# A change to a kernel

A Trainium2 kernel in Tile for eight cores. Each change is traced through the code before it is run; then its result is given, and at the end why.

## The inputs

From the reference program:

~~~python
D_MODEL = 1024
BATCH = 1
SEQ = 1024
DEPTH = 1
A_HEADS = 4
A_HEAD_DIM = 64
A_WIDTH = A_HEADS * A_HEAD_DIM
IDX_HEADS = 4
IDX_DIM = 64
TOPK_MAX = 256
B_GROUPS = 4
B_WIDTH = 256
B_GROUP_DIM = B_WIDTH // B_GROUPS
CHUNK = 128
C_HEADS = 4
C_HEAD_DIM = 32
C_V_DIM = 2 * C_HEAD_DIM
C_WIDTH = C_HEADS * C_V_DIM
N_BRANCH = 3
D_FF = 4 * D_MODEL
Q_BLOCK = 128
EPS = 1e-6
NEG = -1e30
IN_SIZES = (
    A_WIDTH, A_WIDTH, A_WIDTH,
    IDX_HEADS * IDX_DIM, IDX_DIM, IDX_HEADS,
    2 * B_WIDTH,
    C_HEADS * 2 * C_HEAD_DIM,
    C_HEADS * 2 * C_HEAD_DIM,
    C_WIDTH,
    N_BRANCH * D_MODEL,
)
N_IN = sum(IN_SIZES)
kernel_name = "hybrid_dsa_gmlp_diffattn_gated"
_first_inputs = setup_float32
_narrow_inputs = setup_float32
~~~

The reference program's inputs, by name, type and shape, before any split over the cores:

~~~text
x: bfloat16 [1, 1024, 1024]
attn_norm_g: bfloat16 [1, 1024]
w_in: bfloat16 [1, 1024, 5444]
idx_k_norm_g: bfloat16 [1, 64]
idx_k_norm_b: bfloat16 [1, 64]
sgu_norm_g: bfloat16 [1, 256]
sgu_norm_b: bfloat16 [1, 256]
sgu_w_s: bfloat16 [1, 4, 128, 128]
sgu_b_s: bfloat16 [1, 4, 128]
diff_lambda: bfloat16 [1, 4, 32]
diff_subln_g: bfloat16 [1, 64]
w_branch_a: bfloat16 [1, 256, 1024]
w_branch_b: bfloat16 [1, 256, 1024]
w_branch_c: bfloat16 [1, 256, 1024]
w_out: bfloat16 [1, 1024, 1024]
mlp_norm_g: bfloat16 [1, 1024]
w_ff1: bfloat16 [1, 1024, 4096]
w_ff2: bfloat16 [1, 4096, 1024]
final_norm_g: bfloat16 [1024]
~~~

## The kernel

This version passes the check below.

~~~python
import math
import numpy as np
import ml_dtypes
import concourse.bass as bass
import concourse.tile as tile
from concourse import mybir
from concourse.libnrt import PhysicalAddress, get_dma_mask_from_physical, logical_to_physical_core_id
from concourse.masks import make_identity
F32 = mybir.dt.float32
F16 = mybir.dt.float16
BF = mybir.dt.bfloat16
I16 = mybir.dt.int16
AF = mybir.ActivationFunctionType
OP = mybir.AluOpType
AX = mybir.AxisListType
ALL = [list(range(8))]
EPS = 1e-6
NEGV = -(2.0 ** 100)
UT, UK = 2.0 ** 60, 2.0 ** 80
def input_shard_spec():
    return {
        "x": (None, ("core_a", "core_b", "hbm"), None),
        "w_ff1": (None, None, "hbm"),
        "w_ff2": (None, None, "hbm"),
        "final_norm_g": ("hbm",),
    }
def kernel(tc, ins, outs):
    nc = tc.nc
    V, A, G, PE, SY = nc.vector, nc.scalar, nc.gpsimd, nc.tensor, nc.sync
    pos = np.arange(1024)
    cap_t = np.where(pos[None, :] <= pos[:, None], 16256.0, -16256.0)
    cap_d = nc.inline_tensor(cap_t.astype(ml_dtypes.bfloat16), name="cap_tbl")
    p = np.arange(128)
    tri_t = np.concatenate([np.where(p[None, :] <= p[:, None], 0.0, NEGV), np.where(p[None, :] >= p[:, None], 0.0, NEGV)], axis=1)
    tri_d = nc.inline_tensor(tri_t.astype(ml_dtypes.bfloat16), name="tri_tbl")
    from contextlib import ExitStack
    es = ExitStack()
    cp = es.enter_context(tc.tile_pool(name="cp", bufs=1))
    wp = es.enter_context(tc.tile_pool(name="wp", bufs=12))
    sp = es.enter_context(tc.tile_pool(name="sp", bufs=3))
    st = es.enter_context(tc.tile_pool(name="st", bufs=4))
    ps = es.enter_context(tc.psum_pool(name="ps", bufs=2))
    def after(ld, target):
        tc.add_manual_dep(ld.ins, target.ins.name, mybir.DependencyInfo(mybir.DependencyClass.Sync, mybir.DependencyReason.DATA), reason="order of loads")
    w_in = ins["w_in"][0]
    loads = []
    def ld(dst, src):
        i = SY.dma_start(out=dst, in_=src)
        loads.append(i)
        return i
    def throttle(n):
        if len(loads) > n:
            after(loads[-1], loads[-1 - n])
    def wt():
        return wp.tile([128, 8, 512], BF, name="w", tag="w")
    def wcols(t, o, a, b):
        return ld(t[:, :, o:o + b - a], w_in[:, a:b].rearrange("(k p) n -> p k n", p=128))
    xt = cp.tile([128, 1024], BF, name="xt")
    ld(xt[:], ins["x"][0])
    g12 = cp.tile([16, 128], BF, name="g12")
    ld(g12[0:8, :], ins["attn_norm_g"][0].rearrange("(k p) -> k p", p=128))
    ld(g12[8:16, :], ins["mlp_norm_g"][0].rearrange("(k p) -> k p", p=128))
    w_idx = wt()
    wcols(w_idx, 0, 768, 1092)
    w_qk = wt()
    wcols(w_qk, 0, 1604, 2116)
    kgb = cp.tile([128, 2], BF, name="kgb")
    for i in range(2):
        ld(kgb[64 * i:64 * i + 64, 0:1], ins["idx_k_norm_g"].rearrange("a d -> d a"))
        ld(kgb[64 * i:64 * i + 64, 1:2], ins["idx_k_norm_b"].rearrange("a d -> d a"))
    w_cv = wt()
    wcols(w_cv, 0, 2116, 2372)
    pid = SY.partition_id()
    tri = cp.tile([128, 2, 128], BF, name="tri")
    ld(tri[:], tri_d[:].rearrange("p (a b) -> p a b", a=2))
    wsg = cp.tile([128, 4, 128], BF, name="wsg")
    ld(wsg[:], ins["sgu_w_s"][0].rearrange("g t s -> t g s"))
    cap = sp.tile([128, 1024], BF, name="cap", tag="capeqn", bufs=1)
    ika = cp.tile([128, 8, 128], F16, name="ika")
    cr = cp.tile([128, 8, 128], F16, name="cr")
    yr = cp.tile([128, 8, 64], F16, name="yr")
    kva = sp.tile([128, 8, 520], F16, name="kva", tag="kva", bufs=1)
    hTa = [wp.tile([128, 8, 4, 128], F16, name="w", tag="w") for _ in range(2)]
    gs = wp.tile([128, 8, 3, 128], F16, name="w", tag="w")
    gt = cp.tile([128, 8, 384], F16, name="gt")
    gtb = gt[:].rearrange("p r (c t) -> p (r c) t", c=3)
    es.enter_context(tc.manual_schedule(engines={mybir.EngineType.PE, mybir.EngineType.Activation, mybir.EngineType.DVE, mybir.EngineType.Pool, mybir.EngineType.SP}))
    ecc = ExitStack()
    cc = ecc.enter_context(tc.collective(replica_groups=ALL, shared_outs=[ika[:], cr[:], yr[:], kva[:], hTa[0][:], hTa[1][:], gt[:]], sems=7))
    warm = cp.tile([128, 512], BF, name="warm")
    V.memset(warm[:], 0.5)
    kqT = cp.tile([128, 2, 8, 128], F16, name="kqT")
    qT = cp.tile([128, 4, 128], F16, name="qT")
    mpad = cp.tile([128, 8, 34], F16, name="mpad")
    G.memset(mpad[:], 0.0)
    G.memset(gs[:, 0, 0, 0:2], 0.0)
    wa0 = st.tile([128, 1], F32, name="wa0")
    A.activation(wa0[:], warm[:, 0:1], AF.Square)
    mhalf = cp.tile([128, 4], F32, name="mhalf")
    G.memset(mhalf[:], -0.5)
    idb = cp.tile([128, 128], BF, name="idb")
    make_identity(nc, idb[:])
    idf = cp.tile([128, 128], F16, name="idf")
    make_identity(nc, idf[:])
    ones = cp.tile([128, 1024], BF, name="ones")
    vaug = cp.tile([128, 8, 65], F16, name="vaug")
    kvm = cp.tile([128, 520], F16, name="kvm")
    def warmup(n, tag="O"):
        pw = ps.tile([128, 512], F32, name="pw", tag=tag)
        for _ in range(n):
            PE.matmul(pw[:], warm[:, 0:128], warm[:], start=True, stop=True)
    warmup(6)
    def rstd_of(ss, n, mul):
        m = st.tile([128, n], F32, name="rs_m", tag=f"rs_m{n}")
        V.tensor_scalar(m[:], ss, mul, EPS, OP.mult, OP.add)
        r = st.tile([128, n], F32, name="rs_r", tag=f"rs_r{n}")
        G.tensor_tensor(r[:], m[:], mhalf[:, 0:n], OP.pow)
        return r
    def rstd_two(s):
        m = st.tile([128, 1], F32, name="rs_m", tag="rs_m1")
        V.tensor_scalar(m[:], s[:, 0:1], s[:, 1:2], EPS, OP.add, OP.add)
        r = st.tile([128, 1], F32, name="rs_r", tag="rs_r1")
        G.tensor_tensor(r[:], m[:], mhalf[:, 0:1], OP.pow)
        return r
    def transpose4(src, ident, dt):
        t = ps.tile([128, 4, 128], dt, name="tp", tag="T")
        for k in range(4):
            PE.transpose(t[:, k, :], src[:, k * 128:(k + 1) * 128], ident[:])
        return t
    def bcast(ap, shape):
        return ap.to_broadcast(shape)
    j1 = sp.tile([128, 1024], BF, name="j1", tag="junk", bufs=1)
    s1 = st.tile([128, 2], F32, name="s1")
    A.activation(j1[:, 0:512], xt[:, 0:512], AF.Square, scale=1.0 / 32, accum_out=s1[:, 0:1])
    V.scalar_tensor_tensor(j1[:, 512:1024], xt[:, 512:1024], 1.0 / 1024, xt[:, 512:1024], OP.mult, OP.mult, accum_out=s1[:, 1:2])
    r1 = rstd_two(s1)
    tg = ps.tile([128, 16], BF, name="tg", tag="T")
    PE.transpose(tg[:], g12[:], idb[0:16, 0:16])
    gT = cp.tile([128, 16], F32, name="gT")
    A.copy(gT[:], tg[:])
    warmup(3)
    xh = sp.tile([128, 1024], F16, name="xh", tag="junk", bufs=1)
    V.tensor_scalar(xh[:], xt[:], r1[:], None, OP.mult)
    hT = cp.tile([128, 8, 128], F16, name="hT")
    th = [ps.tile([128, 5, 128], F16, name="th", tag="T") for _ in range(2)]
    for k in (5, 6, 7):
        PE.transpose(th[1][:, k - 5, :], xh[:, k * 128:(k + 1) * 128], idf[:])
    for k in range(5):
        PE.transpose(th[0][:, k, :], xh[:, k * 128:(k + 1) * 128], idf[:])
    for k in (5, 6, 7):
        A.activation(hT[:, k, :], th[1][:, k - 5, :], AF.Copy, scale=gT[:, k:k + 1])
    for a, b in ((0, 3), (3, 5)):
        V.tensor_tensor(hT[:, a:b, :], th[0][:, a:b, :], bcast(gT[:, a:b].unsqueeze(2), [128, b - a, 128]), OP.mult)
    pik = ps.tile([128, 512], F32, name="pik", tag="O")
    for k in range(8):
        PE.matmul(pik[:, 0:68], hT[:, k, :], w_idx[:, k, 256:324], start=(k == 0), stop=(k == 7))
    bst = st.tile([128, 6], F32, name="bst")
    V.bn_stats(bst[:], pik[:, 0:64])
    mv = st.tile([128, 2], F32, name="mv")
    V.bn_aggr(mv[:], bst[:])
    rk = rstd_of(mv[:, 1:2], 1, 1.0)
    piq = ps.tile([128, 512], F32, name="piq", tag="O")
    for c in range(2):
        for k in range(8):
            PE.matmul(piq[:, c * 128:c * 128 + 128], w_idx[:, k, c * 128:c * 128 + 128], hT[:, k, :], start=(k == 0), stop=(k == 7))
    qiT = cp.tile([128, 2, 128], F16, name="qiT")
    A.activation(qiT[:].rearrange("p c t -> p (c t)"), piq[:, 0:256], AF.Copy, scale=2.0 ** -6)
    kn = sp.tile([128, 2, 64], F16, name="kn", bufs=1)
    i_kn = V.tensor_scalar(kn[:], bcast(pik[:, 0:64].unsqueeze(1), [128, 2, 64]), mv[:, 0:1], rk[:], OP.subtract, OP.mult)
    tk = ps.tile([128, 128], F16, name="tk", tag="T")
    PE.transpose(tk[:], kn[:].rearrange("p a d -> p (a d)"), idf[:])
    pc = ps.tile([128, 512], F32, name="pc", tag="O")
    for k in range(8):
        PE.matmul(pc[:], hT[:, k, :], w_qk[:, k, :], start=(k == 0), stop=(k == 7))
    ikm = cp.tile([128, 128], F16, name="ikm")
    i_ikm = V.tensor_scalar(ikm[:], tk[:], kgb[:, 0:1], kgb[:, 1:2], OP.mult, OP.add)
    inc = cc.remote_dma_broadcast_einops(ika[:], ikm[:], remote_sem=cc.sems[0], repeat="R p f -> S p R f")
    cc.wait_inc(cc.sems[0], inc, acquire=[ika[:]])
    G.memset(kqT[:], 0.0)
    G.memset(kqT[32:34, 1, :, :], 256.0)
    G.memset(qT[:], 0.0)
    wi = cp.tile([128, 4], F32, name="wi")
    V.tensor_copy(wi[:], pik[:, 64:68])
    wa_ = st.tile([128, 1], F32, name="wa_")
    V.tensor_reduce(wa_[:], wi[:], AX.X, OP.max, apply_absolute_value=True)
    V.tensor_scalar(wa_[:], wa_[:], 1e-30, None, OP.max)
    wr_ = st.tile([128, 1], F32, name="wr_")
    V.reciprocal(wr_[:], wa_[:])
    V.tensor_scalar(wi[:], wi[:], wr_[:], None, OP.mult)
    dw = cp.tile([128, 4, 128], F16, name="dw")
    for h in range(4):
        i_dw = V.tensor_scalar(dw[:, h, :], idf[:], wi[:, h:h + 1], None, OP.mult)
    am2_ = st.tile([128, 2], F32, name="am2_")
    def dots(dst, h, n):
        b0 = 64 * (h % 2)
        PE.matmul(dst, qiT[b0:b0 + 64, h // 2, :], ika[b0:b0 + 64, 4 * n:4 * n + 4, :].rearrange("p r t -> p (r t)"), start=True, stop=True)
    rl = [[sp.tile([128, 2, 512], F16, name="rl", bufs=4) for _ in range(2)] for _ in range(2)]
    def wsum(n):
        psc = ps.tile([128, 512], F32, name="psc", tag="O")
        for h in range(4):
            PE.matmul(psc[:], dw[:, h, :], rl[n][h // 2][:, h % 2, :], start=(h == 0), stop=(h == 3))
        return psc
    pd = [ps.tile([128, 2, 512], F32, name="pd", tag="S") for _ in range(2)]
    for hp in range(2):
        for j in range(2):
            dots(pd[hp][:, j, :], 2 * hp + j, 0)
    pdt = [ps.tile([128, 512], F32, name="pdt", tag="T") for _ in range(2)]
    for j in range(2):
        dots(pdt[j][:], j, 1)
    i_r = A.activation(rl[0][1][:], pd[1][:], AF.Relu)
    A.activation(rl[1][0][:, 0, :], pdt[0][:], AF.Relu)
    pcv = ps.tile([128, 512], F32, name="pcv", tag="O")
    for k in range(8):
        PE.matmul(pcv[:, 0:256], hT[:, k, :], w_cv[:, k, 0:256], start=(k == 0), stop=(k == 7))
    cs = cp.tile([128, 8, 128], F16, name="cs")
    V.tensor_copy(cs[:, :, 0:32], pc[:, 0:256].rearrange("p (m d) -> p m d", m=8))
    V.tensor_copy(cs[:, :, 32:64], pc[:, 256:512].rearrange("p (m d) -> p m d", m=8))
    for c in range(2):
        i_cs = A.copy(cs[:, c:8:2, 64:128], pcv[:, 0:256].rearrange("p (m d) -> p m d", m=4))
    inc = cc.remote_dma_broadcast_einops(cr[:], cs[:], remote_sem=cc.sems[1], rearrange="R P S F -> S P R F")
    cc.wait_inc(cc.sems[1], inc, acquire=[cr[:]])
    after(ld(cap[:], cap_d[bass.ds(pid * 128, 128), :]), i_ikm)
    w_gs = wt()
    after(ld(w_gs[:, :, 0:384], w_in[:, bass.ds(pid * 384 + 2372, 384)].rearrange("(k p) n -> p k n", p=128)), i_ikm)
    fgr = cp.tile([1, 512], BF, name="fgr")
    ld(fgr[:], ins["final_norm_g"][:].partition_broadcast(1))
    fg = cp.tile([128, 512], BF, name="fg")
    bs4 = cp.tile([4, 128], BF, name="bs4")
    ld(bs4[:], ins["sgu_b_s"][0])
    dl = cp.tile([128, 4, 32], BF, name="dl")
    ld(dl[:], ins["diff_lambda"][0].partition_broadcast(128))
    w_uv = wt()
    aq_ = ld(w_uv[:, 0:4, :], w_in[0:512, 1092:1604].rearrange("(k p) n -> p k n", p=128))
    ld(w_uv[:, 4:8, :], w_in[512:1024, 1092:1604].rearrange("(k p) n -> p k n", p=128))
    w_aq = wt()
    wcols(w_aq, 0, 0, 512)
    w_av = wt()
    wcols(w_av, 0, 512, 768)
    vgb = cp.tile([128, 2, 256], BF, name="vgb")
    ld(vgb[:, 0, :], ins["sgu_norm_g"][0].partition_broadcast(128))
    ld(vgb[:, 1, :], ins["sgu_norm_b"][0].partition_broadcast(128))
    slg = cp.tile([128, 1], BF, name="slg")
    for i in range(2):
        ld(slg[i * 64:(i + 1) * 64, :], ins["diff_subln_g"].rearrange("a d -> d a"))
    big = []
    def big_ld(dst, src, ahead=3):
        k = dst.shape[1] // 2
        for i in range(2):
            big.append(ld(dst[:, i * k:i * k + k], src[:, i * k:i * k + k]))
            if len(big) > ahead:
                after(big[-1], big[-1 - ahead])
    def ld_br(nm):
        t = wt()
        v = t[:, 0:4, :].rearrange("p (k n) c -> p k (n c)", k=2)
        big_ld(v, ins[nm][0].rearrange("(k p) n -> p k n", p=128))
        w_br.append(v)
    w_br = []
    ld_br("w_branch_b")
    ld_br("w_branch_c")
    ld_br("w_branch_a")
    w_o = []
    for i in range(2):
        t = wt()
        big_ld(t[:], ins["w_out"][0][:, 512 * i:512 * (i + 1)].rearrange("(k p) n -> p k n", p=128))
        w_o.append(t)
    w1, w2 = [], []
    for i in range(4):
        t = wt()
        big_ld(t[:], ins["w_ff1"][0][:, 512 * i:512 * (i + 1)].rearrange("(k p) n -> p k n", p=128), 2)
        w1.append(t)
    for i in range(4):
        t = wt()
        big_ld(t[:], ins["w_ff2"][0][1024 * i:1024 * (i + 1), :].rearrange("(k p) n -> p k n", p=128), 2)
        w2.append(t)
    V.tensor_scalar(rl[0][0][:], pd[0][:], 0.0, None, OP.max)
    pd3 = ps.tile([128, 2, 512], F32, name="pd", tag="S")
    for j in range(2):
        dots(pd3[:, j, :], 2 + j, 1)
    A.activation(rl[1][0][:, 1, :], pdt[1][:], AF.Relu)
    sc0 = wsum(0)
    V.tensor_scalar(rl[1][1][:], pd3[:], 0.0, None, OP.max)
    V.tensor_reduce(am2_[:, 0:1], sc0[:], AX.X, OP.max, apply_absolute_value=True)
    sc1 = wsum(1)
    V.tensor_reduce(am2_[:, 1:2], sc1[:], AX.X, OP.max, apply_absolute_value=True)
    tq = ps.tile([64, 8, 128], F16, name="tq", tag="T")
    for r in range(8):
        PE.transpose(tq[:, r, :], cr[:, r, 0:64], idf[:])
    warmup(4, "T")
    for a in range(0, 8, 4):
        for c in range(2):
            i_kq = A.copy(kqT[0:32, c, a:a + 4, :], tq[32 * c:32 * c + 32, a:a + 4, :])
            if not a and not c:
                after(aq_, i_kq)
    qcT, kcT = kqT[:, 0, :, :], kqT[:, 1, :, :]
    am = st.tile([128, 1], F32, name="am")
    V.tensor_scalar(am[:], am2_[:, 0:1], am2_[:, 1:2], 1e-30, OP.max, OP.max)
    V.tensor_scalar(am[:], am[:], 1.0 / 16000, None, OP.mult)
    ar = st.tile([128, 1], F32, name="ar")
    V.reciprocal(ar[:], am[:])
    key = cp.tile([128, 1024], I16, name="key")
    for n, sc in ((0, sc0), (1, sc1)):
        V.scalar_tensor_tensor(key[:, 512 * n:512 * n + 512], sc[:], ar[:], cap[:, 512 * n:512 * n + 512], OP.mult, OP.min)
    for i in range(2):
        inc = cc.remote_dma_broadcast_einops(hTa[i][:].rearrange("p r a b -> p r (a b)"), hT[:, 4 * i:4 * i + 4, :].rearrange("p a b -> p (a b)"), remote_sem=cc.sems[4 + i], repeat="R p f -> S p R f")
        cc.wait_inc(cc.sems[4 + i], inc, acquire=[hTa[i][:]])
    G.memset(vaug[:, :, 64:65], 1.0)
    G.memset(kvm[:, 256:520], 1.0)
    G.tensor_copy(vaug[:, :, 0:64], cr[:, :, 64:128])
    G.memset(ones[:], 1.0)
    mxc = cp.tile([128, 8], F32, name="mxc")
    Sx = {}
    def c_s(i):
        S = Sx[i] = ps.tile([128, 1024], F32, name="Sc", tag="S")
        for c in range(i // 4 + 1):
            hi = min(4 * c + 4, i + 1)
            diag = hi == i + 1
            PE.matmul(S[:, 512 * c:128 * hi], qcT[:, i, :], kcT[:, 4 * c:hi, :].rearrange("p a b -> p (a b)"), start=True, stop=not diag)
            if diag:
                PE.matmul(S[:, 128 * i:128 * i + 128], idb[:], tri[:, 0, :], start=False, stop=True)
    scs = {}
    def c_half(i):
        w = 128 * (i + 1)
        scs[i] = sp.tile([128, 1024], BF, name="scb", tag="rl", bufs=4)
        A.copy(scs[i][:, 0:w], Sx[i][:, 0:w])
    def c_max(i):
        w = 128 * (i + 1)
        V.tensor_scalar(scs[i][:, 0:w], scs[i][:, 0:w], 1.0, -3.0e38, OP.mult, OP.max, accum_out=mxc[:, i:i + 1])
    uv = sp.tile([128, 512], F32, name="uv", bufs=1)
    wsT = cp.tile([128, 4, 128], BF, name="wsT")
    bs = cp.tile([128, 4], F32, name="bs")
    pu_ = []
    def b0():
        pu_.append(ps.tile([128, 512], F32, name="puv", tag="O"))
        for k in range(4):
            PE.matmul(pu_[0][:], hT[:, k, :], w_uv[:, k, :], start=(k == 0), stop=False)
    def b1():
        puv = pu_[0]
        for k in range(4, 8):
            PE.matmul(puv[:], hT[:, k, :], w_uv[:, k, :], start=False, stop=(k == 7))
        tw = ps.tile([128, 5, 128], BF, name="tw", tag="T")
        for g in range(4):
            PE.transpose(tw[:, g, :], wsg[:, g, :], idb[:])
        PE.transpose(tw[:, 4, 0:4], bs4[:], idb[0:4, 0:4])
        ux = sp.tile([128, 512], F32, name="ux", tag="mg", bufs=2)
        A.copy(ux[:], puv[:])
        G.tensor_tensor(uv[:], ux[:], ux[:], OP.mult)
        G.tensor_scalar(uv[:], uv[:], 0.044715, 1.0, OP.mult, OP.add)
        G.tensor_tensor(uv[:], uv[:], ux[:], OP.mult)
        uvs.append(ux)
        A.copy(wsT[:], tw[:, 0:4, :])
        A.copy(bs[:], tw[:, 4, 0:4])
        G.affine_select(out=wsT[:], in_=wsT[:], compare_op=OP.is_ge, fill=0.0, base=0, pattern=[[0, 4], [1, 128]], channel_multiplier=-1)
    bst2 = st.tile([128, 6], F32, name="bst2")
    mv2 = st.tile([128, 2], F32, name="mv2")
    rv = st.tile([128, 1], F32, name="rv")
    vt = sp.tile([128, 256], F32, name="vt", bufs=1)
    vnb = sp.tile([128, 256], BF, name="vnb", bufs=1)
    yb = sp.tile([128, 256], BF, name="yb", bufs=1)
    def b3():
        G.tensor_scalar(rv[:], mv2[:, 1:2], EPS, None, OP.add)
        G.tensor_tensor(rv[:], rv[:], mhalf[:, 0:1], OP.pow)
        G.tensor_scalar(vt[:], uv[:, 256:512], mv2[:, 0:1], rv[:], OP.subtract, OP.mult)
        G.tensor_tensor(vt[:], vt[:], vgb[:, 0, :], OP.mult)
        G.tensor_tensor(vnb[:], vt[:], vgb[:, 1, :], OP.add)
    def b4():
        psg = ps.tile([128, 512], F32, name="psg", tag="O")
        for g in range(4):
            PE.matmul(psg[:, g * 64:g * 64 + 64], wsT[:, g, :], vnb[:, g * 64:g * 64 + 64], start=(g == 0), stop=(g == 3))
        for g in range(4):
            A.activation(vt[:, g * 64:g * 64 + 64], psg[:, g * 64:g * 64 + 64], AF.Identity, bias=bs[:, g:g + 1])
        G.tensor_tensor(yb[:], vt[:], uv[:, 0:256], OP.mult)
    uvs = []
    def gelu():
        A.activation(uv[:], uv[:], AF.Tanh, scale=math.sqrt(2 / math.pi))
        G.tensor_scalar(uv[:], uv[:], 1.0, 0.5, OP.add, OP.mult)
        G.tensor_tensor(uv[:], uv[:], uvs[0][:], OP.mult)
    def mnc0():
        V.tensor_scalar(mpad[:, :, 32:33], mxc[:].unsqueeze(2), -1.0 / 256, None, OP.mult)
    def mnc1():
        V.scalar_tensor_tensor(mpad[:, :, 33:34], mxc[:].unsqueeze(2), -1.0 / 256, mpad[:, :, 32:33], OP.mult, OP.subtract)
    def c_row():
        for a in range(0, 8, 4):
            tm = ps.tile([128, 4, 128], F32, name="tm", tag="T")
            for i in range(a, a + 4):
                PE.matmul(tm[0:34, i - a, :], mpad[:, i, :], idf[:], start=True, stop=True)
            A.copy(kqT[32:34, 0, a:a + 4, :], tm[32:34, :, :])
    ys = cp.tile([128, 8, 64], F16, name="ys")
    po_ = {}
    def c_st(i):
        S = ps.tile([128, 8, 128], F32, name="ScT", tag="S")
        for j in range(i + 1):
            PE.matmul(S[:, j, :], kqT[:, 1, j, :], kqT[:, 0, i, :], start=True, stop=(j != i))
        PE.matmul(S[:, i, :], idb[:], tri[:, 1, :], start=False, stop=True)
        pT = sp.tile([128, 8, 128], F16, name="pT", bufs=3)
        A.activation(pT[:, 0:i + 1, :], S[:, 0:i + 1, :], AF.Exp, scale=32 ** -0.5)
        return pT
    def c_pv(i, pT):
        if i % 4 == 0:
            po_[i // 4] = ps.tile([128, 4, 65], F32, name="poc", tag="T")
        for j in range(i + 1):
            PE.matmul(po_[i // 4][:, i % 4, :], pT[:, j, :], vaug[:, j, :], start=(j == 0), stop=(j == i))
    def c_norm(g):
        rc4 = st.tile([128, 4, 1], F32, name="rc4")
        V.reciprocal(rc4[:], po_[g][:, :, 64:65])
        V.tensor_tensor(ys[:, 4 * g:4 * g + 4, :], po_[g][:, :, 0:64], bcast(rc4[:], [128, 4, 64]), OP.mult)
    incs = {}
    def c_back():
        incs["y"] = cc.remote_dma_broadcast_einops(yr[:], ys[:], remote_sem=cc.sems[2], rearrange="R P S F -> S P R F")
    def c_back_wait():
        cc.wait_inc(cc.sems[2], incs["y"], acquire=[yr[:]])
    pk_ = []
    def a_k(cs_):
        if not pk_:
            pk_.append(ps.tile([128, 512], F32, name="pk", tag="O"))
        for c in cs_:
            for k in range(8):
                PE.matmul(pk_[0][:, c * 128:c * 128 + 128], w_aq[:, k, c * 128:c * 128 + 128], hT[:, k, :], start=(k == 0), stop=(k == 7))
    def a_v():
        pv = ps.tile([128, 512], F32, name="pv", tag="O")
        for k in range(8):
            PE.matmul(pv[:, 0:256], hT[:, k, :], w_av[:, k, 0:256], start=(k == 0), stop=(k == 7))
        A.copy(kvm[:, 0:256], pk_[0][:, 256:512])
        A.copy(kvm[:, 256:516].rearrange("p (h d) -> p h d", h=4)[:, :, 0:64], pv[:, 0:256].rearrange("p (h d) -> p h d", h=4))
        for b in range(2):
            A.copy(qT[64 * b:64 * b + 64, b:4:2, :], pk_[0][64 * b:64 * b + 64, 0:256].rearrange("p (c t) -> p c t", c=2))
        incs["a"] = cc.remote_dma_broadcast_einops(kva[:], kvm[:], remote_sem=cc.sems[3], repeat="R p f -> S p R f")
    nlam = cp.tile([128, 1], F32, name="nlam")
    slf = cp.tile([128, 1], F32, name="slf")
    le = st.tile([128, 2], F32, name="le")
    ls = st.tile([128, 2], F32, name="ls")
    lt_ = st.tile([128, 2, 32], F32, name="lt_", bufs=1)
    def lam0():
        V.tensor_tensor(lt_[:], dl[:, 0:4:2, :], dl[:, 1:4:2, :], OP.mult)
    def lam1():
        V.tensor_reduce(ls[:], lt_[:], AX.X, OP.add)
    def lam_exp():
        A.activation(le[:], ls[:], AF.Exp)
    def lam2():
        V.tensor_scalar(nlam[:], le[:, 1:2], le[:, 0:1], -0.2, OP.subtract, OP.add)
    yc = cp.tile([128, 4, 64], F32, name="yc")
    ycn = sp.tile([128, 4, 64], F16, name="ycn", bufs=1)
    ysq = sp.tile([128, 4, 64], F32, name="ysq", bufs=1)
    def yc1():
        G.tensor_scalar(slf[:], slg[:], 0.8, None, OP.mult)
        G.tensor_scalar(yc[:], yr[:, 1:8:2, :], nlam[:], None, OP.mult)
        G.tensor_tensor(yc[:], yc[:], yr[:, 0:8:2, :], OP.add)
        G.tensor_tensor(ysq[:], yc[:], yc[:], OP.mult)
    yss = st.tile([128, 4], F32, name="yss")
    def yc2():
        V.tensor_reduce(yss[:], ysq[:], AX.X, OP.add)
    def yc3():
        ry = st.tile([128, 4], F32, name="ry")
        G.tensor_scalar(ry[:], yss[:], 1.0 / 64, EPS, OP.mult, OP.add)
        G.tensor_tensor(ry[:], ry[:], mhalf[:], OP.pow)
        G.tensor_tensor(ycn[:], yc[:], bcast(ry[:].unsqueeze(2), [128, 4, 64]), OP.mult)
    pg_, gth_ = {}, {}
    def gate_mm(u, ks=range(8)):
        j, h = u // 2, 4 * (u % 2)
        if ks[0] == 0:
            pg_[u] = ps.tile([128, 512], F32, name="pg", tag="O")
        for k in ks:
            PE.matmul(pg_[u][:], w_gs[:, k, 128 * j:128 * j + 128], hTa[k // 4][:, h:h + 4, k % 4, :], start=(k == 0), stop=(k == 7))
    def gate_tanh(u):
        gth_[u] = sp.tile([128, 512], F16, name="gth", bufs=3)
        A.activation(gth_[u][:], pg_[u][:], AF.Tanh, scale=0.5)
    def gate_add(u, E=G):
        h = 4 * (u % 2)
        E.tensor_scalar(gs[:, h:h + 4, u // 2, :], gth_[u][:].rearrange("p (s t) -> p s t", s=4), 1.0, None, OP.add)
    def gate(u, ks=range(8)):
        gate_mm(u, ks)
        if ks[-1] == 7:
            gate_tanh(u)
            gate_add(u)
    def gates_back():
        incs["g"] = cc.remote_dma_broadcast_einops(gt[:], gs[:].rearrange("p s c t -> p s (c t)"), remote_sem=cc.sems[6], rearrange="R P S F -> S P R F")
        cc.wait_inc(cc.sems[6], incs["g"], acquire=[gt[:]])
    pbs_, mgs = {}, {}
    yT_ = {}
    def branch_t(j, tag):
        y, dt, idn = ((yb[:], BF, idb), (ycn[:].rearrange("p h d -> p (h d)"), F16, idf))[j]
        ty = ps.tile([128, 2, 128], dt, name="ty", tag=tag)
        for k in range(2):
            PE.transpose(ty[:, k, :], y[:, k * 128:k * 128 + 128], idn[:])
        yT = yT_[j] = sp.tile([128, 2, 128], dt, name=f"yT{j}", bufs=1)
        if j == 1:
            A.activation(yT[:], ty[:], AF.Copy, scale=slf[:])
        else:
            A.copy(yT[:], ty[:])
        pbs_[j] = sp.tile([128, 8, 128], F16, name="pbs", bufs=2)
    def branch_p(j, n, tag, yT):
        pb = ps.tile([128, 4, 128], F32, name="pb", tag=tag)
        for c in range(4):
            q = slice((4 * n + c) * 128, (4 * n + c) * 128 + 128)
            for k in range(2):
                PE.matmul(pb[:, c, :], w_br[j][:, k, q], yT[:, k, :], start=(k == 0), stop=(k == 1))
        return pb
    def branch_m(j, n, tag="O"):
        A.copy(pbs_[j][:, 4 * n:4 * n + 4, :], branch_p(j, n, tag, yT_[j])[:])
    def tmul(j, n, E=G):
        if j not in mgs:
            mgs[j] = sp.tile([128, 8, 128], F16, name="mg", tag="mg", bufs=2)
        a = slice(4 * n, 4 * n + 4)
        E.tensor_tensor(mgs[j][:, a, :], gtb[:, 8 * (j + 1) + 4 * n:8 * (j + 1) + 4 * n + 4, :], pbs_[j][:, a, :], OP.mult)
    def tsum(n, E=G):
        a = slice(4 * n, 4 * n + 4)
        E.tensor_tensor(mgs[0][:, a, :], mgs[0][:, a, :], mgs[1][:, a, :], OP.add)
    cand = cp.tile([128, 1], F32, name="cand")
    V.memset(cand[:], 0.0)
    cmp = sp.tile([128, 1024], BF, name="cmp", tag="junk", bufs=1)
    def bisect(b, f1=None, f2=None):
        cnt = st.tile([128, 1], F32, name="cnt")
        V.tensor_scalar(cmp[:], key[:], cand[:], 0.0, OP.is_ge, OP.add, accum_out=cnt[:])
        if f1 is not None:
            f1()
        d = st.tile([128, 1], F32, name="d")
        if b > 0:
            V.tensor_scalar(d[:], cnt[:], 255.5, 0.5, OP.is_ge, OP.subtract)
        else:
            V.tensor_scalar(d[:], cnt[:], 255.5, 1.0, OP.is_ge, OP.subtract)
        if f2 is not None:
            f2()
        if b > 0:
            V.scalar_tensor_tensor(cand[:], d[:], float(2 ** b), cand[:], OP.mult, OP.add)
        else:
            V.tensor_tensor(cand[:], d[:], cand[:], OP.add)
    pts = {}
    def cstep(i, fill=None):
        pts[i] = c_st(i)
        if fill is not None:
            fill()
        if i > 0:
            c_pv(i - 1, pts[i - 1])
    def cm(i):
        return lambda: c_max(i)
    def seq(*fs):
        def f():
            for g in fs:
                g()
        return f
    lo, hi = range(4), range(4, 8)
    lo, hi = range(4), range(4, 8)
    for i in range(2):
        c_s(i)
        c_half(i)
    bisect(14, cm(0), cm(1))
    for i in range(2, 4):
        c_s(i)
        c_half(i)
    gate_mm(0, lo)
    gate_mm(1, lo)
    bisect(13, cm(2), cm(3))
    for i in range(4, 6):
        c_s(i)
        c_half(i)
    gate_mm(0, hi)
    bisect(12, lam0, lam1)
    lam_exp()
    gate_tanh(0)
    for i in range(6, 8):
        c_s(i)
        c_half(i)
    b0()
    b1()
    gate_mm(1, hi)
    gate_tanh(1)
    bisect(11, cm(4), cm(5))
    bisect(10, cm(6), cm(7))
    bisect(9, mnc0, mnc1)
    c_row()
    bisect(8)
    bisect(7, lam2, None)
    cstep(0, lambda: gate_mm(2))
    gelu()
    gate_tanh(2)
    cstep(1, lambda: a_k((2, 3)))
    cstep(2, lambda: a_k((0, 1)))
    cstep(3, a_v)
    bisect(6)
    cstep(4)
    bisect(5)
    cstep(5)
    pfg = ps.tile([128, 512], F32, name="pfg", tag="O")
    PE.matmul(pfg[:], ones[0:1, 0:128], fgr[:], start=True, stop=True)
    bisect(4)
    cstep(6)
    bisect(3, lambda: V.bn_stats(bst2[:], uv[:, 256:512]), lambda: V.bn_aggr(mv2[:], bst2[:]))
    b3()
    for u in range(3):
        gate_add(u)
    cstep(7)
    gate_mm(3, lo)
    c_pv(7, pts[7])
    gate_mm(3, hi)
    bisect(2)
    bisect(1)
    bisect(0)
    cc.wait_inc(cc.sems[3], incs["a"], acquire=[kva[:]])
    V.tensor_scalar(cand[:], cand[:], -16100.0, None, OP.max)
    nbias = st.tile([128, 1], F32, name="nbias")
    V.tensor_scalar(nbias[:], cand[:], -1.0, -0.5, OP.mult, OP.add)
    eqn = sp.tile([128, 1024], BF, name="eqn", tag="capeqn", bufs=1)
    V.tensor_scalar(eqn[:], key[:], cand[:], -UT, OP.is_equal, OP.mult)
    cbig = st.tile([128, 1], F32, name="cbig")
    V.tensor_scalar(cbig[:], cand[:], -UK, None, OP.mult)
    sg = st.tile([128, 1], F32, name="sg")
    sgj = sp.tile([128, 1024], BF, name="sgj", tag="junk", bufs=1)
    A.activation(sgj[:], key[:], AF.Sign, bias=nbias[:], accum_out=sg[:])
    kd = sp.tile([128, 1024], BF, name="kd", tag="mg", bufs=2)
    A.activation(kd[:], key[:], AF.Identity, bias=cbig[:], scale=UK)
    A.copy(fg[:], pfg[:])
    gate_tanh(3)
    c_norm(0)
    cum = sp.tile([128, 1024], F32, name="cum", tag="sm", bufs=3)
    V.tensor_tensor_scan(cum[:], ones[:], eqn[:], 0.0, OP.mult, OP.add)
    needn = st.tile([128, 1], F32, name="needn")
    V.tensor_scalar(needn[:], sg[:], 0.5 * UT, 255.5 * UT, OP.mult, OP.add)
    c_norm(1)
    c_back()
    c_back_wait()
    ex = sp.tile([128, 1024], BF, name="ex", tag="mg", bufs=2)
    V.scalar_tensor_tensor(ex[:], cum[:], needn[:], kd[:], OP.subtract, OP.add)
    V.tensor_scalar(ex[:], ex[:], 0.0, None, OP.min)
    def a_s(h):
        ch = h // 2
        S = ps.tile([128, 1024], F32, name="Sa", tag="S")
        for n in range(2):
            PE.matmul(S[:, n * 512:n * 512 + 512], qT[:, h, :], kva[:, 4 * n:4 * n + 4, ch * 128:ch * 128 + 128], start=True, stop=True)
        return S
    Ss = [a_s(0), a_s(1)]
    gate_mm(4)
    b4()
    yc1()
    gate_add(3)
    sms = {}
    def a_max(h):
        sm = sms[h] = sp.tile([128, 1024], F32, name="sm", tag="sm", bufs=3)
        mn = sms[h, 0] = st.tile([128, 1], F32, name="mn")
        V.tensor_tensor_reduce(sm[:], Ss[h][:], ex[:], -0.125, 3.0e38, OP.add, OP.min, mn[:])
    def a_exp(h):
        pa = sp.tile([128, 1024], F16, name="pa", tag="rl", bufs=4)
        A.activation(pa[:], sms[h][:], AF.Exp, bias=sms[h, 0][:], scale=-1.0)
        pas.append(pa)
    def a_t(pa, engs):
        pT = sp.tile([128, 8, 128], F16, name="pT", bufs=3)
        for i in range(2):
            t = transpose4(pa[:, 512 * i:512 * i + 512], idf, F16)
            if engs[i] is A:
                A.copy(pT[:, 4 * i:4 * i + 4, :], t[:])
            else:
                V.tensor_copy(pT[:, 4 * i:4 * i + 4, :], t[:])
        return pT
    def a_pv(h, pT):
        for j in range(8):
            PE.matmul(oa[:, h, :], pT[:, j, :], kva[:, j, 256 + 65 * h:256 + 65 * h + 65], start=(j == 0), stop=(j == 7))
    pas = []
    a_max(0)
    gate_tanh(4)
    gate_add(4, V)
    gate_mm(5)
    a_exp(0)
    gate_tanh(5)
    Ss.append(a_s(2))
    a_max(1)
    gate_add(5, V)
    gates_back()
    yc2()
    yc3()
    a_exp(1)
    Ss.append(a_s(3))
    a_max(2)
    a_exp(2)
    branch_t(0, "T")
    oa = ps.tile([128, 4, 65], F32, name="oa", tag="O")
    pT0 = a_t(pas[0], (V, V))
    ecc.close()
    a_max(3)
    pb0_ = [branch_p(0, 0, "S", yT_[0]), branch_p(0, 1, "O", yT_[0])]
    pT1 = a_t(pas[1], (A, V))
    a_exp(3)
    a_pv(0, pT0)
    branch_t(1, "S")
    for n in range(2):
        A.copy(pbs_[0][:, 4 * n:4 * n + 4, :], pb0_[n][:])
    pT2 = a_t(pas[2], (V, V))
    a_pv(1, pT1)
    pT3 = a_t(pas[3], (V, V))
    branch_m(1, 0)
    branch_m(1, 1, "S")
    a_pv(2, pT2)
    a_pv(3, pT3)
    warmup(3, "T")
    tmul(0, 1)
    tmul(1, 1)
    tsum(1)
    tmul(0, 0, V)
    ra = st.tile([128, 4, 1], F32, name="ra")
    V.reciprocal(ra[:], oa[:, :, 64:65])
    ya = sp.tile([128, 4, 64], F16, name="ya", bufs=1)
    V.tensor_tensor(ya[:], oa[:, :, 0:64], bcast(ra[:], [128, 4, 64]), OP.mult)
    tmul(1, 0, V)
    ty = ps.tile([128, 2, 128], F16, name="ty", tag="T")
    for k in range(2):
        PE.transpose(ty[:, k, :], ya[:].rearrange("p h d -> p (h d)")[:, k * 128:k * 128 + 128], idf[:])
    warmup(1)
    yaT = sp.tile([128, 2, 128], F16, name="yaT", bufs=1)
    V.tensor_copy(yaT[:], ty[:])
    mT = sp.tile([128, 8, 128], BF, name="mT", tag="rl", bufs=4)
    mga = sp.tile([128, 8, 128], F16, name="mga", tag="rl", bufs=4)
    tsum(0, V)
    pbs2 = [branch_p(2, n, "T", yaT) for n in range(2)]
    for n in range(2):
        a = slice(4 * n, 4 * n + 4)
        V.tensor_tensor(mga[:, a, :], gtb[:, a, :], pbs2[n][:], OP.mult)
        V.tensor_tensor(mT[:, a, :], mga[:, a, :], mgs[0][:, a, :], OP.add)
    x1b = sp.tile([128, 1024], BF, name="x1b", tag="junk", bufs=1)
    h2T = sp.tile([128, 8, 128], BF, name="h2T", tag="rl", bufs=4)
    po = [ps.tile([128, 512], F32, name="po", tag="O") for _ in range(2)]
    def w_out(n, ks):
        for k in ks:
            PE.matmul(po[n][:], mT[:, k, :], w_o[n][:, k, :], start=(k == 0), stop=(k == 7))
    def x1_of(n):
        sl = slice(n * 512, n * 512 + 512)
        V.scalar_tensor_tensor(x1b[:, sl], po[n][:], 0.5, xt[:, sl], OP.mult, OP.add)
    def h2_of(n):
        t = [ps.tile([128, 2, 128], BF, name="tp", tag="T") for _ in range(2)]
        for k in (2, 3, 0, 1):
            PE.transpose(t[k // 2][:, k % 2, :], x1b[:, (4 * n + k) * 128:(4 * n + k + 1) * 128], idb[:])
        for k in range(2, 4):
            A.activation(h2T[:, 4 * n + k, :], t[1][:, k - 2, :], AF.Copy, scale=gT[:, 8 + 4 * n + k:9 + 4 * n + k])
        V.tensor_tensor(h2T[:, 4 * n:4 * n + 2, :], t[0][:], bcast(gT[:, 8 + 4 * n:10 + 4 * n].unsqueeze(2), [128, 2, 128]), OP.mult)
    aTg = [wt() for _ in range(2)]
    aTv = [t[:].rearrange("p (a b) c -> p a (b c)", a=2) for t in aTg]
    h2g = sp.tile([128, 8, 128], BF, name="h2g", tag="rl", bufs=4)
    xg = sp.tile([128, 2, 513], F32, name="xg", tag="sm", bufs=3)
    ecc = ExitStack()
    cc = ecc.enter_context(tc.collective(replica_groups=ALL, shared_outs=[t[:] for t in aTg] + [h2g[:], xg[:]], sems=6))
    def arms():
        for arm in tc.SwitchCoreId([mybir.EngineType.Pool], n=256):
            lg = arm.logical
            yield lg % 8, [int(logical_to_physical_core_id(lg - lg % 8 + r, arm.node_id_4, trn_type="TRN2")) for r in range(8)]
    def send(phys, me, moves, sem):
        m = 0xFFFF
        for to, _, _ in moves:
            m &= get_dma_mask_from_physical(phys[me], phys[to])
        pieces = []
        for to, dst, src in moves:
            pa = PhysicalAddress.from_phys(phys[to])
            pieces.append(([src], [bass.Dst(dst, rid=pa.rid, pnc=pa.pnc, write_sem=sem.sem)]))
        cc.remote_dma_fused([bass.RemoteDMATransfer(dma_engine_mask=m, pieces=pieces)])
    pf_ = {}
    def ff1(u, f, ks):
        if (u, f) not in pf_:
            pf_[u, f] = ps.tile([128, 4, 128], F32, name="pf", tag="S")
        pf = pf_[u, f]
        for k in ks:
            for j in range(4):
                rhs = h2g[:, k, :] if u else h2T[:, k, :]
                PE.matmul(pf[:, j, :], w1[f][:, k, j * 128:j * 128 + 128], rhs, start=(k == 0 and j == 0), stop=(k == 7 and j == 3))
    w_out(0, lo)
    w_out(0, hi)
    x1_of(0)
    w_out(1, lo)
    h2_of(0)
    w_out(1, hi)
    x1_of(1)
    ff1(0, 0, lo)
    h2_of(1)
    ff1(0, 1, lo)
    for me, phys in arms():
        for n in range(2):
            a = slice(4 * n, 4 * n + 4)
            send(phys, me, [(me ^ 1, h2g[:, a, :], h2T[:, a, :])], cc.sems[n])
    for n in range(2):
        cc.wait_inc(cc.sems[n], 16, acquire=[h2g[:, 4 * n:4 * n + 4, :]])
    ff1(0, 0, hi)
    ff1(0, 1, hi)
    aT = sp.tile([128, 2, 4, 520], BF, name="aT", tag="kva", bufs=1)
    s2 = st.tile([128, 2], F32, name="s2")
    rq = st.tile([128, 1], F32, name="rq")
    x1 = sp.tile([128, 2, 513], F32, name="x1", tag="sm", bufs=3)
    def norm2():
        j2 = sp.tile([128, 1024], BF, name="j2", tag="mg", bufs=2)
        for n in range(2):
            sl = slice(n * 512, n * 512 + 512)
            V.scalar_tensor_tensor(x1[:, n, 0:512], po[n][:], 0.5, xt[:, sl], OP.mult, OP.add)
            A.activation(j2[:, sl], x1[:, n, 0:512], AF.Square, scale=1.0 / 32, accum_out=s2[:, n:n + 1])
        ss2 = st.tile([128, 1], F32, name="ss2")
        V.tensor_scalar(ss2[:], s2[:, 0:1], s2[:, 1:2], EPS, OP.add, OP.add)
        V.reciprocal(rq[:], ss2[:])
        V.tensor_copy(x1[:, :, 512:513], bcast(rq[:].unsqueeze(2), [128, 2, 1]))
    for u in range(2):
        for f in range(4):
            if u or f > 1:
                ff1(u, f, range(8))
            rr = sp.tile([128, 4, 128], BF, name="rr", bufs=2)
            A.activation(rr[:], pf_[u, f][:], AF.Relu)
            V.tensor_tensor(aT[:, u, f, 0:512].rearrange("p (a b) -> p a b", a=4), rr[:], rr[:], OP.mult)
            if u == 0 and f == 1:
                norm2()
    wa1 = st.tile([128, 1], F32, name="wa1")
    A.activation(wa1[:], warm[:, 0:1], AF.Sqrt)
    for me, phys in arms():
        b, c = me - me % 2, me % 2
        for u in range(2):
            p = (c + u) % 2
            for f in range(4):
                send(phys, me, [(b + d, aTv[c][:, p, f * 512:f * 512 + 512], aT[:, u, f, 0:512]) for d in range(2)], cc.sems[5 if p else 3 + c])
            if u == 0:
                send(phys, me, [(b + d, xg[:, c, :], x1[:, d, :]) for d in range(2)], cc.sems[2])
    cc.wait_inc(cc.sems[2], 32, acquire=[xg[:]])
    for c in range(2):
        cc.wait_inc(cc.sems[3 + c], 64, acquire=[aTv[c][:, 0, :]])
    cc.wait_inc(cc.sems[5], 128, acquire=[aTv[c][:, 1, :] for c in range(2)])
    ecc.close()
    x2 = sp.tile([128, 2, 513], F32, name="x2", tag="sm", bufs=3)
    s3 = cp.tile([128, 2, 4], F32, name="s3")
    j3 = sp.tile([128, 512], BF, name="j3", tag="junk", bufs=1)
    ob = sp.tile([128, 2, 512], BF, name="ob", tag="mg", bufs=2)
    s8 = cp.tile([128, 2, 4, 2, 4], F32, name="s8")
    epsc = cp.tile([128, 1], F32, name="epsc")
    ogs = [wt(), wt()]
    G.memset(epsc[:], EPS)
    G.memset(s3[:], 0.0)
    G.memset(s8[:], 0.0)
    for o in ogs:
        G.memset(o[:].bitcast(F32), 0.0)
    ov = [o[:].rearrange("p (r h) c -> p r (h c)", r=4) for o in ogs]
    out_r = outs[0][0].rearrange("(r p) f -> p r f", p=128)
    ecc = ExitStack()
    cc = ecc.enter_context(tc.collective(replica_groups=ALL, shared_outs=[o[:] for o in ogs] + [s8[:]], sems=4, alternate_barrier_sems=True))
    cuts = (((0, 256), (256, 512)), ((0, 256), (256, 384), (384, 448), (448, 512)))
    def rows(p):
        pieces, pys = cuts[p], {}
        def mm(i, ks):
            a, b = pieces[i]
            if i not in pys:
                pys[i] = ps.tile([128, 512], F32, name="py", tag="O")
            for c in ks:
                for q in range(16):
                    PE.matmul(pys[i][:, 0:b - a], aTv[c][:, p, q * 128:q * 128 + 128], w2[2 * c + q // 8][:, q % 8, a:b], start=(c == 0 and q == 0), stop=(c == 1 and q == 15))
        if p == 0:
            mm(0, (0,))
            mm(1, (0,))
        for i, (a, b) in enumerate(pieces):
            mm(i, (0, 1) if p else (1,))
            py = pys[i]
            V.scalar_tensor_tensor(x2[:, p, a:b], py[:, 0:b - a], xg[:, p, 512:513], xg[:, p, a:b], OP.mult, OP.add)
            A.activation(j3[:, a:b], x2[:, p, a:b], AF.Square, scale=1.0 / 32, accum_out=s3[:, p, i:i + 1])
            V.tensor_tensor(ob[:, p, a:b], x2[:, p, a:b], fg[:, a:b], OP.mult)
        for me, phys in arms():
            g, c = me // 2, me % 2
            for a, b in pieces:
                send(phys, me, [(0, ov[p][:, g, 512 * c + a:512 * c + b], ob[:, p, a:b])], cc.sems[p])
            send(phys, me, [(0, s8[:, p, g, c, :], s3[:, p, :])], cc.sems[2 + p])
            if me == 0:
                inc = sum(bin(get_dma_mask_from_physical(k, phys[0])).count("1") for k in phys)
                cc.wait_inc(cc.sems[2 + p], inc, acquire=[s8[:, p]])
                cc.wait_inc(cc.sems[p], len(pieces) * inc, acquire=[ov[p]])
    def store(p):
        sr = st.tile([128, 4], F32, name="sr")
        V.tensor_reduce(sr[:], s8[:, p].rearrange("p g c i -> p g (c i)"), axis=AX.X, op=OP.add)
        m3 = st.tile([128, 4], F32, name="m3")
        A.activation(m3[:], sr[:], AF.Sqrt, bias=epsc[:])
        r3 = st.tile([128, 4], F32, name="r3")
        V.reciprocal(r3[:], m3[:])
        for g in range(4):
            if g == 2:
                A.activation(ov[p][:, g, :], ov[p][:, g, :], AF.Copy, scale=r3[:, g:g + 1])
            else:
                V.tensor_scalar(ov[p][:, g, :], ov[p][:, g, :], r3[:, g:g + 1], None, OP.mult)
            SY.dma_start(out=out_r[:, 2 * g + p, :], in_=ov[p][:, g, :])
    rows(0)
    store(0)
    rows(1)
    store(1)
    ecc.close()
    es.close()
~~~

## The check

Each version is built for the chip and then run in the instruction-level simulator with its race detector on. The run must end, and the outputs must be finite and agree with the reference within bounds. A version can fail by a data race, a semaphore race, a deadlock, NaN or inf, wrong values, a read of memory that it has not written, or a refusal by the build. The simulator fills memory that was never written with NaN and refuses most reads of bytes that still belong to an earlier tile. Tile gives a tile its slot at its first write; tiles of one tag take their slots in the order in which the code first writes them, while other ready work may be reordered; a deadlock over slots is found when the kernel is built.

## Change 1, to the kernel above

~~~diff
--- before.py
+++ after.py
@@ -368,6 +368,7 @@
             PE.matmul(psg[:, g * 64:g * 64 + 64], wsT[:, g, :], vnb[:, g * 64:g * 64 + 64], start=(g == 0), stop=(g == 3))
         for g in range(4):
             A.activation(vt[:, g * 64:g * 64 + 64], psg[:, g * 64:g * 64 + 64], AF.Identity, bias=bs[:, g:g + 1])
+    def b5():
         G.tensor_tensor(yb[:], vt[:], uv[:, 0:256], OP.mult)
     uvs = []
     def gelu():
@@ -475,18 +476,20 @@
         incs["g"] = cc.remote_dma_broadcast_einops(gt[:], gs[:].rearrange("p s c t -> p s (c t)"), remote_sem=cc.sems[6], rearrange="R P S F -> S P R F")
         cc.wait_inc(cc.sems[6], incs["g"], acquire=[gt[:]])
     pbs_, mgs = {}, {}
-    yT_ = {}
+    yT_, ty_ = {}, {}
     def branch_t(j, tag):
         y, dt, idn = ((yb[:], BF, idb), (ycn[:].rearrange("p h d -> p (h d)"), F16, idf))[j]
         ty = ps.tile([128, 2, 128], dt, name="ty", tag=tag)
         for k in range(2):
             PE.transpose(ty[:, k, :], y[:, k * 128:k * 128 + 128], idn[:])
         yT = yT_[j] = sp.tile([128, 2, 128], dt, name=f"yT{j}", bufs=1)
+        ty_[j] = ty
+        pbs_[j] = sp.tile([128, 8, 128], F16, name="pbs", bufs=2)
+    def branch_e(j):
         if j == 1:
-            A.activation(yT[:], ty[:], AF.Copy, scale=slf[:])
+            A.activation(yT_[j][:], ty_[j][:], AF.Copy, scale=slf[:])
         else:
-            A.copy(yT[:], ty[:])
-        pbs_[j] = sp.tile([128, 8, 128], F16, name="pbs", bufs=2)
+            A.copy(yT_[j][:], ty_[j][:])
     def branch_p(j, n, tag, yT):
         pb = ps.tile([128, 4, 128], F32, name="pb", tag=tag)
         for c in range(4):
@@ -571,6 +574,7 @@
     bisect(7, lam2, None)
     cstep(0, lambda: gate_mm(2))
     gelu()
+    gate_add(0)
     gate_tanh(2)
     cstep(1, lambda: a_k((2, 3)))
     cstep(2, lambda: a_k((0, 1)))
@@ -585,8 +589,8 @@
     cstep(6)
     bisect(3, lambda: V.bn_stats(bst2[:], uv[:, 256:512]), lambda: V.bn_aggr(mv2[:], bst2[:]))
     b3()
-    for u in range(3):
-        gate_add(u)
+    gate_add(1)
+    gate_add(2)
     cstep(7)
     gate_mm(3, lo)
     c_pv(7, pts[7])
@@ -607,8 +611,9 @@
     A.activation(sgj[:], key[:], AF.Sign, bias=nbias[:], accum_out=sg[:])
     kd = sp.tile([128, 1024], BF, name="kd", tag="mg", bufs=2)
     A.activation(kd[:], key[:], AF.Identity, bias=cbig[:], scale=UK)
+    b4()
+    gate_tanh(3)
     A.copy(fg[:], pfg[:])
-    gate_tanh(3)
     c_norm(0)
     cum = sp.tile([128, 1024], F32, name="cum", tag="sm", bufs=3)
     V.tensor_tensor_scan(cum[:], ones[:], eqn[:], 0.0, OP.mult, OP.add)
@@ -617,6 +622,7 @@
     c_norm(1)
     c_back()
     c_back_wait()
+    b5()
     ex = sp.tile([128, 1024], BF, name="ex", tag="mg", bufs=2)
     V.scalar_tensor_tensor(ex[:], cum[:], needn[:], kd[:], OP.subtract, OP.add)
     V.tensor_scalar(ex[:], ex[:], 0.0, None, OP.min)
@@ -628,9 +634,8 @@
         return S
     Ss = [a_s(0), a_s(1)]
     gate_mm(4)
-    b4()
+    branch_t(0, "T")
     yc1()
-    gate_add(3)
     sms = {}
     def a_max(h):
         sm = sms[h] = sp.tile([128, 1024], F32, name="sm", tag="sm", bufs=3)
@@ -654,31 +659,34 @@
             PE.matmul(oa[:, h, :], pT[:, j, :], kva[:, j, 256 + 65 * h:256 + 65 * h + 65], start=(j == 0), stop=(j == 7))
     pas = []
     a_max(0)
+    a_max(1)
     gate_tanh(4)
+    a_exp(0)
+    branch_e(0)
+    Ss.append(a_s(2))
+    gate_mm(5, lo)
+    a_exp(1)
+    gate_add(3, V)
+    a_max(2)
+    Ss.append(a_s(3))
+    pT0 = a_t(pas[0], (V, V))
+    gate_mm(5, hi)
+    yc2()
+    yc3()
     gate_add(4, V)
-    gate_mm(5)
-    a_exp(0)
+    a_exp(2)
+    a_max(3)
     gate_tanh(5)
-    Ss.append(a_s(2))
-    a_max(1)
     gate_add(5, V)
     gates_back()
-    yc2()
-    yc3()
-    a_exp(1)
-    Ss.append(a_s(3))
-    a_max(2)
-    a_exp(2)
-    branch_t(0, "T")
-    oa = ps.tile([128, 4, 65], F32, name="oa", tag="O")
-    pT0 = a_t(pas[0], (V, V))
     ecc.close()
-    a_max(3)
     pb0_ = [branch_p(0, 0, "S", yT_[0]), branch_p(0, 1, "O", yT_[0])]
     pT1 = a_t(pas[1], (A, V))
     a_exp(3)
+    oa = ps.tile([128, 4, 65], F32, name="oa", tag="O")
     a_pv(0, pT0)
     branch_t(1, "S")
+    branch_e(1)
     for n in range(2):
         A.copy(pbs_[0][:, 4 * n:4 * n + 4, :], pb0_[n][:])
     pT2 = a_t(pas[2], (V, V))
~~~

### Trace

1. The hunks, in the diff's order.
- `b4` loses its last line; the Pool product `yb = vt * uv[:, 0:256]` becomes `b5`.
- `branch_t` is split: transposes and tile creation stay, with `ty_[j]` kept; the Activation evacuation becomes `branch_e(j)`.
- `gate_add(0)` moves up to just after `gelu()`; it touches `gth_[0]` and `gs`.
- `gate_add(1)` and `gate_add(2)` stay after `b3()`.
- `b4()` moves up to just after the `kd` activation; `gate_tanh(3)` follows it, then `A.copy(fg[:], pfg[:])`. PSUM tag "O" is involved.
- `b5()` goes after `c_back_wait()`.
- `branch_t(0, "T")` takes the old place of `b4()`; `gate_add(3)` leaves there.
- The attention section is reordered: `a_max`, `a_exp`, `a_s`, `gate_mm(5)` in halves, `yc2`, `yc3`, `gate_add(3..5)`, `a_t(pas[0])`. Tags "S", "T", "O", "sm", "rl", "gth" and "pT" are involved.
- `oa` is created after `a_exp(3)`, and `branch_e(1)` follows `branch_t(1, "S")`.

2. `b5`. Does anything read `yb` before it is written? The only reader is `branch_t(0, "T")`, which comes after `b5()`. `vt` is filled by the four `A.activation(vt[...], psg[...])` lines in `b4`, which precede `b5()` in the code, so Tile can see the producer. Pool reads only SBUF here (`vt`, `uv`). This closes.

3. `branch_e`. `yT_[0]` is created in `branch_t(0)`, first written in `branch_e(0)`, and read by `branch_p(0, 0, "S", yT_[0])` later. `yT_[1]` is written by `branch_e(1)` before `branch_m(1, 0)`. `slf` is written by `yc1()`, well before. Names and dtypes agree, so this closes.

4. `gate_add(0)` after `gelu()`. `gth_[0]` was written by `gate_tanh(0)` before `b0()`. The output `gs[:, 0:4, 0, :]` was partly zeroed by an earlier Pool memset, which Tile orders. The tag "gth" has three slots: units 0, 1 and 2 fill them, and `gate_tanh(3)` reuses unit 0's, whose last reader is `gate_add(0)`. This closes.

5. The move of `b4()`. How many "O" slots are free when `psg` is first written?
The pool is `ps = tc.psum_pool(name="ps", bufs=2)`. Tag "S" holds [128, 1024] F32, which is 4096 bytes or two banks, times two slots: four banks. "T" and "O" hold one bank each, times two slots: four more. That fills the eight banks the Trainium skill's PSUM page gives; by `bufs=2`, "O" has exactly two slots.

6. The "O" tiles by first write, from the scheduled section:
- `pg_[0]` and `pg_[1]` take both slots (`gate_mm(0, lo)`, `gate_mm(1, lo)`).
- `puv` in `b0()` follows the release of `pg_[0]` by `gate_tanh(0)`, which stands before it.
- `pg_[2]` follows the release of `puv` by `A.copy(ux[:], puv[:])` in `b1`, which stands before `gate_tanh(1)`.
- `pk` follows the release of `puv` by `A.copy(ux[:], puv[:])` in `b1`.
- `pv` in `a_v` follows the release of `pg_[2]` by `gate_tanh(2)`, issued before `cstep(1, ...)`.
- `pfg` follows the release of `pv`, by its copy in `a_v`.
- `pg_[3]` (`gate_mm(3, lo)` after `cstep(7)`) follows the release of `pk`, also by the copies in `a_v`.
At this point both slots are held, by `pfg` and `pg_[3]`.

7. Who releases these two? `pfg` has one reader, `A.copy(fg[:], pfg[:])`. `pg_[3]` has one reader, the activation in `gate_tanh(3)`. Both run on Activation. The changed order there is:
~~~
A.activation(kd[:], key[:], AF.Identity, bias=cbig[:], scale=UK)
b4()
gate_tanh(3)
A.copy(fg[:], pfg[:])
~~~
`b4()` begins with `psg = ps.tile([128, 512], F32, name="psg", tag="O")`, then four PE matmuls, then four Activation instructions reading `psg`.

8. Could the readers run ahead of `b4`? The section is under `tc.manual_schedule(engines={... PE, ... Activation, DVE, Pool, SP})`, entered before it and closed only by `es.close()`. All five engines are named, so each follows the order written. The Trainium skill's PSUM page states that the ScalarE queue is strict FIFO. The `psg` activations therefore stand in front of `gate_tanh(3)` and the `fg` copy.

9. The cycle:
- The first `psg` matmul needs an "O" slot, so it waits for the `fg` copy or for `gate_tanh(3)`.
- Each of those stands behind `A.activation(vt[...], psg[...], ...)` on Activation.
- That activation waits for the `psg` matmuls.
Does any "O" tile end earlier to break it? Both occupants were counted in step 6, and neither has another reader. Before the change, `A.copy(fg[:], pfg[:])` and `gate_tanh(3)` preceded both `gate_mm(4)` and `b4()`, so both slots were drained before the next two "O" tiles. The moved call removes exactly that. No data value alters the cycle.

10. "T" after the change: `ty` for `branch_t(0, "T")` takes a `poc` slot, and `c_norm(0)` and `c_norm(1)` precede it. `branch_e(0)` drains it after `a_exp(0)`. The transposes of `a_t(pas[0], ...)` come later and are drained by DVE. No cycle here.

11. "S" and "sm": `a_s(2)` takes the slot of `Ss[0]`, last read by `a_max(0)`; `a_s(3)` follows `a_max(1)`. `sm` tiles 0 and 1 sit beside `cum`; tile 2 reuses `cum`, last read when `ex` is formed; tile 3 reuses tile 0, last read by `a_exp(0)`. These close.

12. Later "O" tiles: `gate_mm(5, lo)` follows `gate_tanh(4)` on Activation, and `oa` comes after `gate_tanh(5)`. `branch_m(1, 0)` needs the slot of `pb0_[1]`, whose copy is written earlier than `branch_m`. Taken alone these orders work; all lie behind the cycle of step 9.

13. Weighing. The renamed pieces, the gate slots and the attention reorder all hold. The slot cycle on "O" is certain on every schedule that keeps the declared order: two slots, held by `pfg` and `pg_[3]`, and a third tile whose consumers precede both releases on one in-order engine. Because it is a slot wait, the build should find it, ahead of any numerical result. The forecast is a deadlock; the remaining doubt is whether the builder lets the two drains pass `b4` on Activation.

Verdict before the run: it deadlocks (chance of passing: 4 in 100).

### Result

The version deadlocked.

~~~text
concourse.bass_interp.DeadlockException: Deadlock detected!
Tile w_359 (needed by I-360, InstDMACopy from kernel.py::48) is waiting for a slot of tag 'w' (without tag= or offset=, a tile's tag is its name) of pool 'wp' (bufs=12); all of that tag's slots are held by w_136, w_137, w_138, w_313, w_335, w_338, w_341, w_344, w_347, w_350, w_353, w_356.
Tile psg_840 (needed by I-841, InstMatmult from kernel.py::368) is waiting for a slot of tag 'O' of pool 'ps' (bufs=2); all of that tag's slots are held by pfg_738, pg_795.
If the tiles on a line above must be live at the same time, raise bufs= for their tag or give some of them another tag.
Core 0, ins I-361, InstDMACopy from kernel.py::48 deadlocked waiting for instruction I-360, InstDMACopy from kernel.py::48 to start in instruction I-361
Core 0, ins I-363, InstDMACopy from kernel.py::48 deadlocked waiting for instruction I-360, InstDMACopy from kernel.py::48 to complete in instruction I-363
Core 0, ins I-367, InstDMACopy from kernel.py::48 deadlocked waiting for instruction I-366, InstDMACopy from kernels/tile_own_584c2168
~~~

## Why change 1 failed

Another version passed the same check. Against the failing version:

~~~diff
--- before.py
+++ after.py
@@ -583,8 +583,6 @@
     cstep(4)
     bisect(5)
     cstep(5)
-    pfg = ps.tile([128, 512], F32, name="pfg", tag="O")
-    PE.matmul(pfg[:], ones[0:1, 0:128], fgr[:], start=True, stop=True)
     bisect(4)
     cstep(6)
     bisect(3, lambda: V.bn_stats(bst2[:], uv[:, 256:512]), lambda: V.bn_aggr(mv2[:], bst2[:]))
@@ -613,7 +611,6 @@
     A.activation(kd[:], key[:], AF.Identity, bias=cbig[:], scale=UK)
     b4()
     gate_tanh(3)
-    A.copy(fg[:], pfg[:])
     c_norm(0)
     cum = sp.tile([128, 1024], F32, name="cum", tag="sm", bufs=3)
     V.tensor_tensor_scan(cum[:], ones[:], eqn[:], 0.0, OP.mult, OP.add)
@@ -696,7 +693,10 @@
     branch_m(1, 1, "S")
     a_pv(2, pT2)
     a_pv(3, pT3)
-    warmup(3, "T")
+    pfg = ps.tile([128, 512], F32, name="pfg", tag="T")
+    PE.matmul(pfg[:], ones[0:1, 0:128], fgr[:], start=True, stop=True)
+    A.copy(fg[:], pfg[:])
+    warmup(2, "T")
     tmul(0, 1)
     tmul(1, 1)
     tsum(1)
~~~

The code decides this: tag "O" has two slots (`bufs=2`), and the message names their holders as pfg_738 and pg_795, with psg_840 waiting for one.

pfg_738 is the tile of `PE.matmul(pfg[:], ones[0:1, 0:128], fgr[:], ...)`; its only reader is `A.copy(fg[:], pfg[:])`. pg_795 is `pg_[3]`, the only gate tile written before `b4()` and not yet drained there, filled by `gate_mm(3, lo)` and `gate_mm(3, hi)`, whose only reader is `gate_tanh(3)`. The change puts `b4()` ahead of both readers. Under `tc.manual_schedule` Activation keeps the written order. The `psg` matmul, I-841, waits for a slot; the `vt` activations wait for that matmul; both releasing instructions stand behind those activations. In the kernel before the change both readers stood before `b4()`.

The `w_359` line is a likely consequence: PE is stuck, so weight tiles are not released and later loads on SP pile up.

Hunks 1 and 2 take `pfg` and its copy out of the stretch. `psg` can then use the slot other than that of `pg_[3]`, drained in `a_v`. Hunk 3 computes `fg` later in tag "T", before `rows` reads it. This removes the cycle itself, not just the report.

On a chip. The build stops while the instructions are being ordered, so no program exists and nothing reaches a chip.

The trace in hindsight. The forecast was right, by the real cause. Steps 6 to 9 decided it: the count of "O" tiles left `pfg` and `pg_[3]` as holders, and the message names pfg_738 and pg_795 with psg_840 waiting. The result settles the doubt in step 13, "whether the builder lets the two drains pass `b4` on Activation": it does not. Steps 10 to 12, on the orders behind the cycle, were not run in this version. The trace did not foresee the `w` line, which is likely downstream.

To carry over. When a manual schedule moves a block that opens a new PSUM tile, list which tiles hold that tag's slots at that point, and check that a slot is free there, or that at least one release does not wait, through data or an engine's written order, for the block itself; in the repair `gate_tanh(3)` still stands behind `b4()`, and the other slot is enough.
